# A change to a kernel

A Trainium2 kernel in Tile for eight cores. Each change is traced through the code before it is run; then its result is given, and at the end why.

## The inputs

From the reference program:

~~~python
D_MODEL = 1024
BATCH = 1
SEQ = 128
DEPTH = 1
DEC_BATCH = 1
DEC_SEQ = 128
PAST_LEN = 128
GRID_W = 64
D_MIX = D_MODEL
CONV_CH = D_MIX // 2
RWKV_DIM = D_MIX - CONV_CH
HEAD_DIM = 64
RWKV_HEADS = RWKV_DIM // HEAD_DIM
CONV_WIDTH = 31
DECAY_LORA = 64
ICLR_LORA = 64
GATE_LORA = 128
N_EXPERTS = 32
TOP_K = 4
D_FF = D_MODEL
SWIGLU_LIMIT = 7.0
SWIGLU_ALPHA = 1.702
ROUTE_BLOCK = 128
RMS_EPS = 1e-6
LN_EPS = 1e-5
GN_EPS = 64e-5
N_MOD = 6
IN_COLS = 2 * CONV_CH + 3 * RWKV_DIM
kernel_name = 'hybrid_conv_rwkv7_moe_diffusion_step'
~~~

The reference program's inputs, by name, type and shape, before any split over the cores:

~~~text
x_prompt: bfloat16 [1, 128, 1024]
x_sample: bfloat16 [1, 128, 1024]
state_wkv_fwd: bfloat16 [1, 1, 8, 64, 64]
state_wkv_bwd: bfloat16 [1, 1, 8, 64, 64]
c: bfloat16 [1, 1024]
c_ctx: bfloat16 [1024]
ada_w: bfloat16 [1, 1024, 6144]
ada_b: bfloat16 [1, 6144]
pre_mix_g: bfloat16 [1, 1024]
post_mix_g: bfloat16 [1, 1024]
pre_ffn_g: bfloat16 [1, 1024]
post_ffn_g: bfloat16 [1, 1024]
w_in: bfloat16 [1, 1024, 2560]
w_out: bfloat16 [1, 1024, 1024]
conv_w: bfloat16 [1, 31, 512]
conv_b: bfloat16 [1, 512]
conv_ln_g: bfloat16 [1, 512]
conv_ln_b: bfloat16 [1, 512]
rw_w0: bfloat16 [1, 2, 512]
rw_w1: bfloat16 [1, 2, 1024, 64]
rw_w2: bfloat16 [1, 2, 64, 512]
rw_a0: bfloat16 [1, 2, 512]
rw_a1: bfloat16 [1, 2, 1024, 64]
rw_a2: bfloat16 [1, 2, 64, 512]
rw_g1: bfloat16 [1, 1024, 128]
rw_g2: bfloat16 [1, 128, 512]
rw_k_k: bfloat16 [1, 512]
rw_k_a: bfloat16 [1, 512]
rw_r_k: bfloat16 [1, 8, 64]
rw_gn_g: bfloat16 [1, 512]
rw_gn_b: bfloat16 [1, 512]
router_w: bfloat16 [1, 1024, 32]
router_b: bfloat16 [1, 32]
w_gu: bfloat16 [1, 32, 1024, 2048]
b_gu: bfloat16 [1, 32, 2048]
w_down: bfloat16 [1, 32, 1024, 1024]
b_down: bfloat16 [1, 32, 1024]
~~~

## The kernel

This version passes the check below. Parts that the changes do not touch are left out, as marked.

~~~python
import numpy as np
import ml_dtypes
import concourse.bass as bass
import concourse.tile as tile
from concourse import mybir
F32 = mybir.dt.float32
BF = mybir.dt.bfloat16
AF = mybir.ActivationFunctionType
OP = mybir.AluOpType
ALL = ("core_a", "core_b", "hbm")
GROUPS = [list(range(8))]
CAP = 96
NPASS = (256 + CAP - 1) // CAP
DECAY = float(np.exp(-0.5))
# ... lines 15 to 35 left out
def kernel(tc, ins, outs):
    nc = tc.nc
    V, S, G, T = nc.vector, nc.scalar, nc.gpsimd, nc.tensor
    nc.scalar.preload_act_table_set("natural_log_exp_and_others")
    p = np.arange(128)
    ident = (p[:, None] == p[None, :])
# ... lines 42 to 44 left out
    selr = (p[:, None] % 16) == np.arange(32)[None, :]
# ... lines 46 to 50 left out
    iota = np.broadcast_to(np.arange(128)[None, :], (128, 128))
    parts = [("ident", ident), ("us", u_s), ("ui", u_i), ("ls", l_s), ("li", l_i), ("id64", id64),
             ("selr", selr), ("hb", hb), ("bo64", bo64), ("iota", iota), ("cols", cols)]
    off, blob = {}, []
    o = 0
    for n, a in parts:
        off[n] = (o, o + a.shape[1])
        o += a.shape[1]
        blob.append(a.astype(np.float32))
    ncst = o + (o % 2)
    blob = np.concatenate(blob + [np.zeros((128, ncst - o), np.float32)], 1).astype(ml_dtypes.bfloat16)
    cst_d = nc.inline_tensor(blob, name="cst")
    pid_sp = nc.sync.partition_id()
    pid_v = nc.vector.partition_id()
    pe = tc.sbuf_pool(name="pe", bufs=1)
    P = pe.__enter__()
# ... lines 67 to 74 stand in the diff
    onesf = P.tile([128, 128], F32, name="onesf")
    meanf = P.tile([128, 128], F32, name="meanf")
    hbf = P.tile([128, 128], F32, name="hbf")
    bgT = P.tile([128, 64], F32, name="bgT")
    bdn = P.tile([4, 1024], BF, name="bdn")
    epst = P.tile([128, 4], F32, name="epst")
    def C(n):
        return cst[:, off[n][0]:off[n][1]]
    V.memset(epst[:, 0:1], 1e-6)
    V.memset(epst[:, 1:2], 1e-5)
    V.memset(epst[:, 2:3], 64e-5)
    V.memset(epst[:, 3:4], 1e-24)
    tp = tc.sbuf_pool(name="trunk", bufs=1)
    W = tp.__enter__()
# ... lines 89 to 91 left out
    def ps(shape, dt=F32):
        cnt[0] += 1
        return PS.tile(shape, dt, name=f"ps{cnt[0]}", tag="ps")
    def w(name, shape, dt=F32, **k):
        return W.tile(shape, dt, name=name, **k)
    def vec(name, tag):
        return W.tile([128, 256], F32, name=name, tag=tag)
    dma = nc.sync.dma_start
    ada_v = ins["ada_w"][0].rearrange("(k p) n -> p k n", p=128)
    win_v = ins["w_in"][0].rearrange("(k p) (j c) -> p k j c", p=128, j=5)
    wts = P.tile([128, 8, 704], BF, name="wts", tag="g2a")
    lora = wts[:, :, 0:384].rearrange("p k (i n) -> p k i n", i=3)
    wpr = wts[:, :, 384:704].rearrange("p k (i n) -> p k i n", i=5)
    early = P.tile([128, 8192], BF, name="early", tag="g2b")
    xr_t = early[:, 0:2048].rearrange("p (q n) -> p q n", q=2)
    adaA = early[:, 2048:4096].rearrange("p (k n) -> p k n", k=8)
    adaB = early[:, 4096:8192].rearrange("p (k n) -> p k n", k=8)
    crow = w("crow", [16, 128], BF)
    rowsA = w("rowsA", [56, 128], BF)
    R_KK, R_KA, R_W0, R_A0, R_RK, R_CB, R_CW, R_POST, R_FFN, R_PFF, R_LG, R_LB = 0, 1, 2, 3, 4, 5, 6, 37, 45, 53, 61, 69
    NR1, NR2 = 37, 77
    rows = w("rows", [NR2, 128], BF)
    rows2 = w("rows2", [40, 128], BF)
    w2b = w("w2b", [128, 2, 64], BF)
    g2b = w("g2b", [128, 64], BF)
    gnr = w("gnr", [128, 2, 64], BF)
# ... lines 118 to 120 left out
    bgr = w("bgr", [64, 128], BF)
    xo = w("xo", [64, 1024], BF)
    G.memset(rows2[:], 0.0)
    G.memset(xo[:], 0.0)
    dma(out=crow[0:8, :], in_=ins["c_ctx"].rearrange("(k p) -> k p", p=128))
    dma(out=crow[8:16, :], in_=ins["c"][0].rearrange("(k p) -> k p", p=128))
    dma(out=cst[:], in_=cst_d[:])
    dma(out=adaA, in_=ada_v[:, :, bass.ds(pid_sp * 256, 256)])
    dma(out=rowsA[0:48, :], in_=ins["ada_b"][0].rearrange("(k p) -> k p", p=128))
    dma(out=rowsA[48:56, :], in_=ins["pre_mix_g"][0].rearrange("(k p) -> k p", p=128))
    for q, n in enumerate(("x_prompt", "x_sample")):
        dma(out=xr_t[:, q, :], in_=ins[n][0])
    for d in range(2):
        dma(out=lora[:, :, 0, d * 64:(d + 1) * 64], in_=ins["rw_w1"][0, d].rearrange("(k p) n -> p k n", p=128))
        dma(out=lora[:, :, 1, d * 64:(d + 1) * 64], in_=ins["rw_a1"][0, d].rearrange("(k p) n -> p k n", p=128))
    def wload(sl):
        dma(out=wpr[:, :, sl, :], in_=win_v[:, :, sl, bass.ds(pid_sp * 64, 64)])
    def dup(ap):
        return ap.unsqueeze(1).broadcast_to([ap.shape[0], 2, 64])
    def row2(r, n=1):
        return rows[r:r + n, :].rearrange("r (h c) -> r h c", h=2)
    dma(out=row2(R_KK), in_=dup(ins["rw_k_k"][0:1, :]))
    dma(out=row2(R_KA), in_=dup(ins["rw_k_a"][0:1, :]))
    dma(out=rows[R_W0:R_W0 + 1, :], in_=ins["rw_w0"][0].rearrange("h c -> (h c)").unsqueeze(0))
    dma(out=rows[R_A0:R_A0 + 1, :], in_=ins["rw_a0"][0].rearrange("h c -> (h c)").unsqueeze(0))
    wload(3)
    wload(2)
    dma(out=row2(R_RK), in_=dup(ins["rw_r_k"][0]))
    dma(out=row2(R_CB), in_=dup(ins["conv_b"][0:1, :]))
    dma(out=row2(R_CW, 31), in_=dup(ins["conv_w"][0]))
    dma(out=w2b[:, 0, :], in_=ins["rw_w2"][0].rearrange("h i c -> (h i) c"))
    dma(out=w2b[:, 1, :], in_=ins["rw_a2"][0].rearrange("h i c -> (h i) c"))
# ... lines 153 to 155 left out
    dma(out=lora[:, :, 2, :], in_=ins["rw_g1"][0].rearrange("(k p) n -> p k n", p=128))
    dma(out=s0r[:, 0, :], in_=ins["state_wkv_fwd"][0, 0, 0])
    dma(out=s0r[:, 1, :], in_=ins["state_wkv_bwd"][0, 0, 0])
    dma(out=g2b[:], in_=ins["rw_g2"][0])
    def load_gu(e, t, ks=range(8), k0=0):
        for k in ks:
            for hh in range(2):
                dma(out=t[:, k - k0, hh * 1024:(hh + 1) * 1024], in_=ins["w_gu"][0, e, k * 128:(k + 1) * 128, hh * 1024:(hh + 1) * 1024])
    def load_dn(e, t):
        for k in range(8):
            dma(out=t[:, k, :], in_=ins["w_down"][0, e, k * 128:(k + 1) * 128, :])
    for k in range(0, 8, 2):
        dma(out=adaB[:, k:k + 2], in_=ada_v[:, k:k + 2, bass.ds(pid_sp * 512 + 2048, 512)])
    dma(out=gnr[:, 0, :], in_=ins["rw_gn_g"][0:1, :].partition_broadcast(128))
    dma(out=gnr[:, 1, :], in_=ins["rw_gn_b"][0:1, :].partition_broadcast(128))
    load_gu(0, gu_t[0], range(0, 2))
    dma(out=rows2[24:32, 0:64], in_=ins["conv_ln_g"][0].rearrange("(k p) -> k p", p=64))
    dma(out=rows2[32:40, 0:64], in_=ins["conv_ln_b"][0].rearrange("(k p) -> k p", p=64))
    for r, n in ((0, "post_mix_g"), (8, "pre_ffn_g"), (16, "post_ffn_g")):
        dma(out=rows2[r:r + 8, :], in_=ins[n][0].rearrange("(k p) -> k p", p=128))
    load_gu(0, gu_t[0], range(2, 8))
    dma(out=rtw[:], in_=ins["router_w"][0].rearrange("(k p) n -> p k n", p=128))
    dma(out=rtb[:], in_=ins["router_b"][0:1, :].partition_broadcast(64))
    for q, n in enumerate(("x_prompt", "x_sample")):
        dma(out=xo[q * 32:q * 32 + 16, :], in_=ins[n][0, bass.ds(pid_sp * 16, 16), :])
    V.memset(onesf[:], 1.0)
    V.memset(meanf[:], 1.0 / 1024)
    V.tensor_copy(identf[:], C("ident"))
# ... lines 184 to 196 left out
    def mods(ada, nj, name):
        pm = ps([128, nj, 4])
        for j in range(nj):
            for k in range(8):
                T.matmul(pm[:, j, :], ada[:, k, j * 128:(j + 1) * 128], cs[:, k, :], start=(k == 0), stop=(k == 7))
        mo = w(name, [128, nj, 2])
        t = w(name + "t", [128, nj, 2])
        S.copy(t[:], pm[:, :, 0:2])
        V.tensor_tensor(mo[:], t[:], pm[:, :, 2:4], OP.add)
        return mo
    def gather(dst, src, pattern, stream):
        with tc.collective(replica_groups=GROUPS, shared_outs=[dst], sems=1, stream=stream) as cc:
            (recv,) = cc.sems
            cc.remote_dma_broadcast_einops(dst, src, remote_sem=recv, repeat=pattern)
            cc.wait_inc(recv, 16, acquire=[dst])
    def a2a(dst, src, pattern, stream):
        with tc.collective(replica_groups=GROUPS, shared_outs=[dst], sems=1, stream=stream) as cc:
            (recv,) = cc.sems
            cc.remote_dma_broadcast_einops(dst, src, remote_sem=recv, rearrange=pattern)
            cc.wait_inc(recv, 16, acquire=[dst])
# ... lines 217 to 221 left out
    fvA = w("fvA", [128, 56])
# ... lines 223 to 238 left out
            V.tensor_scalar(dg[:, a, q, :], C("ident"), rsp[:, a, q:q + 1], None, OP.mult)
# ... lines 240 to 262 left out
    fv = w("fv", [128, NR2])
# ... lines 264 to 276 left out
    g2f = w("g2f", [128, 64])
# ... lines 278 to 296 left out
    cdg = w("cdg", [128, 31, 64], BF)
# ... lines 298 to 320 left out
    def sigmoid(out, in_, nbias, tmp=None):
        t = out if tmp is None else tmp
        if nbias is None:
            S.activation(t, in_, AF.Exp, scale=-1.0)
        else:
            S.activation(t, in_, AF.Exp, scale=-1.0, bias=nbias)
        S.activation(t, t, AF.Ln, bias=1.0)
        S.activation(out, t, AF.Exp, scale=-1.0)
# ... lines 329 to 355 left out
    vt = w("vt", [128, 2, 64])
    S.copy(vt[:], p_v[:])
    p_c, p_g = proj_multi([lambda k: wts[:, k, 384:384 + 128], lambda k: lora[:, k, 2, :]])
    pcs = vec("pcs", "vN")
    S.copy(pcs[:], p_c[:])
    sg = vec("sg", "vO")
# ... lines 362 to 364 left out
    for q in range(2):
        qs = slice(q * 128, (q + 1) * 128)
        V.tensor_tensor_scan(cl[:, qs], ones1, lw[:, qs], 0.0, OP.mult, OP.add)
# ... lines 368 to 370 left out
    eh = w("eh", [128, 2])
    S.activation(eh[:], nht[:], AF.Exp, scale=-1.0)
    Y = vec("Y", "vI")
    for q in range(2):
        qs = slice(q * 128, (q + 1) * 128)
        V.tensor_scalar(Y[:, qs], cl[:, qs], nht[:, q:q + 1], sgn[:, 0:1], OP.add, OP.mult)
    gm = vec("gm", "vH")
    em = vec("em", "vB")
    V.scalar_tensor_tensor(gm[:], lw[:], sgn[:, 1:2], Y[:], OP.mult, OP.add)
    V.scalar_tensor_tensor(em[:], lw[:], sgn[:, 2:3], Y[:], OP.mult, OP.add)
    eG = gm
    eN = vec("eN", "vA")
    eE = em
    S.activation(eE[:], em[:], AF.Exp)
    S.activation(eN[:], gm[:], AF.Exp, scale=-1.0)
    S.activation(eG[:], gm[:], AF.Exp)
    kd = vec("kd", "vK")
    V.tensor_scalar(kd[:], av[:], col(R_KA), omka[:], OP.mult, OP.add)
    V.tensor_tensor(kd[:], kd[:], kf[:], OP.mult)
    ar = w("ar", [128, 2, 2, 128], tag="arT")
    def q3(t):
        return t[:].rearrange("p (q t) -> p q t", q=2)
    V.scalar_tensor_tensor(ar[:, :, 0, :], q3(kk), -1.0, q3(eE), OP.mult, OP.mult)
    bt = vec("bt", "vL")
    V.tensor_tensor(bt[:], kk[:], av[:], OP.mult)
    V.tensor_tensor(bt[:], bt[:], eN[:], OP.mult)
    kt = vec("kt", "vM")
    V.tensor_tensor(kt[:], kd[:], eN[:], OP.mult)
    V.tensor_tensor(ar[:, :, 1, :], q3(rf), q3(eG), OP.mult)
    rkd = vec("rkd", "vI")
    G.tensor_tensor(rkd[:], rf[:], kd[:], OP.mult)
    p_bc = ps([128, 2])
    for q in range(2):
        T.matmul(p_bc[:, q:q + 1], rkd[:, q * 128:(q + 1) * 128], rkc[:], start=True, stop=True)
    bc = w("bc", [128, 2])
    V.tensor_copy(bc[:], p_bc[:])
    ps0 = ps([128, 64], BF)
    T.transpose(ps0[:], s0r[:].rearrange("i d j -> i (d j)"), C("ident")[0:64, 0:64])
    s0s = w("s0s", [128, 64])
    V.tensor_scalar(s0s[:], ps0[:], eh[:, 1:2], None, OP.mult)
    s0b = w("s0b", [128, 2, 64])
    G.memset(s0b[:], 0.0)
    for h in range(2):
        hs = slice(h * 64, h * 64 + 64)
        G.tensor_copy(s0b[hs, h, :], s0s[hs, :])
    wo = P.tile([128, 8, 1024], BF, name="wo", tag="g2a")
    for i in range(2):
        v = ins["w_out"][0, i * 512:(i + 1) * 512, :].rearrange("(r p) n -> p r n", p=64)
        for r in range(0, 8, 2):
            dma(out=wo[i * 64:(i + 1) * 64, r:r + 2], in_=v[:, r:r + 2])
    dma(out=bgr[:], in_=ins["b_gu"][0].rearrange("e (m p) -> (e m) p", p=128))
    dma(out=bdn[:], in_=ins["b_down"][0])
    load_dn(0, dn_t[0])
    load_gu(1, gu_t[1])
    load_dn(1, dn_t[1])
    def bR(ap, n=8):
        return ap.unsqueeze(1).broadcast_to([ap.shape[0], n, ap.shape[1]])
    MT = w("MTt", [128, 2, 2, 2, 2, 128], tag="MT")
    slv = w("slvt", [128, 2048], tag="slv")
    TX = slv[:, 0:1024].rearrange("p (q a d x n) -> p q a d x n", q=2, a=2, d=2, x=2)
    PP = slv[:, 1024:1536].rearrange("p (q a d n) -> p q a d n", q=2, a=2, d=2)
    PD = slv[:, 1536:1792].rearrange("p (q d n) -> p q d n", q=2, d=2)
    Z = slv[:, 1792:2048].rearrange("p (q d n) -> p q d n", q=2, d=2)
    hb_ = [slice(0, 64), slice(64, 128)]
    for d in range(2):
        hs = hb_[d]
        pb = ps([128, 2, 2, 128])
        pA = ps([128, 2, 64])
        for q in range(2):
            T.matmul(pb[:, q].rearrange("p a t -> p (a t)"), bt[hs, q * 128:(q + 1) * 128], ar[hs, q].rearrange("p a t -> p (a t)"), start=True, stop=True)
        for q in range(2):
            for h in range(2):
                T.matmul(pA[hb_[h], q], ar[hs, q, 0, hb_[h]], bt[hs, q * 128 + h * 64:q * 128 + h * 64 + 64], start=True, stop=True)
        V.tensor_tensor(PD[:, :, d, :], pA[:], mdiag[:, d].unsqueeze(1).broadcast_to([128, 2, 64]), OP.mult)
        for q in range(2):
            V.tensor_tensor(MT[:, d, 0, q], pb[:, q], maskb[:, d], OP.mult)
    for d in range(2):
        hs = hb_[d]
        pk = ps([128, 2, 2, 128])
        for q in range(2):
            T.matmul(pk[:, q].rearrange("p a t -> p (a t)"), kt[hs, q * 128:(q + 1) * 128], ar[hs, q].rearrange("p a t -> p (a t)"), start=True, stop=True)
        for q in range(2):
            V.tensor_tensor(MT[:, d, 1, q], pk[:, q], maskb[:, d], OP.mult)
    for q in range(2):
        pz = ps([128, 2, 64])
        for d in range(2):
            if q == 1:
# ... lines 458 to 518 stand in the diff
            pb = [ps([128, 2, 3, 64]) for _ in range(2)]
            for d in range(2):
                for h in range(2):
                    r = hb_[h]
                    Pi = PD[r, q, d, :] if i == 0 else PP[r, q, a0, d, :]
                    Ti = MT[r, d, 0, q, 0, hb_[h]] if i == 0 else TX[r, q, a0, d, 0, :]
                    if i == 0:
                        T.matmul(pb[h][r, d, 0, :], Pi, Ti, start=True, stop=True)
# ... lines 527 to 532 left out
            for h in range(2):
                r = hb_[h]
                if i < 4:
                    S.copy(TX[r, q, a1, :, 0, :], pb[h][r, :, 0, :])
                if i < 5:
                    if h:
                        S.copy(PP[r, q, a1], pb[h][r, :, 2, :])
                    else:
                        V.tensor_copy(PP[r, q, a1], pb[h][r, :, 2, :])
                if i == 0:
                    for d in range(2):
                        V.tensor_tensor(TX[r, q, a1, d, 1, :], MT[r, d, 0, q, 0, hb_[h]], id64f[r], OP.add)
                else:
                    V.tensor_tensor(TX[r, q, a1, :, 1, :], pb[h][r, :, 1, :], TX[r, q, a0, :, 1, :], OP.add)
    U = w("U", [128, 2, 2, 64])
    def half(d, src, first):
        h = d if first else 1 - d
        r = hb_[h]
        pu = ps([128, 2, 64])
        for q in range(2):
            T.matmul(pu[r, q], TX[r, q, 0, d, 1, :], src[r, q, d, :], start=True, stop=True)
        if d:
            S.copy(U[r, :, d, :], pu[r])
        else:
            V.tensor_copy(U[r, :, d, :], pu[r])
    for d in range(2):
        half(d, Z, True)
    for d in range(2):
        r0, r1 = hb_[d], hb_[1 - d]
        pu = ps([128, 2, 64])
        for q in range(2):
            T.matmul(pu[r1, q], MT[r0, d, 0, q, 0, r1], U[r0, q, d, :], start=True, stop=True)
# ... lines 565 to 570 stand in the diff
    G.tensor_tensor(csq[:], cve[:], cve[:], OP.mult)
    V.tensor_reduce(st[:, 0, :], cve[:].rearrange("p r t -> p t r"), mybir.AxisListType.X, OP.add)
    V.tensor_reduce(st[:, 1, :], csq[:].rearrange("p r t -> p t r"), mybir.AxisListType.X, OP.add)
    p_st = ps([64, 64])
    T.matmul(p_st[:], onesf[0:64, 0:64], st[:].rearrange("p a t -> p (a t)"), start=True, stop=True)
    mu = w("mu", [64, 32])
    V.tensor_scalar(mu[:], p_st[:, 0:32], 1.0 / 512, None, OP.mult)
    mu2 = w("mu2", [64, 32])
    V.tensor_tensor(mu2[:], mu[:], mu[:], OP.mult)
    V.scalar_tensor_tensor(mu2[:], p_st[:, 32:64], 1.0 / 512, mu2[:], OP.mult, OP.subtract)
    V.tensor_scalar(mu2[:], mu2[:], 0.0, None, OP.max)
    S.activation(mu2[:], mu2[:], AF.Ln, bias=epst[0:64, 1:2])
    S.activation(mu2[:], mu2[:], AF.Exp, scale=-0.5)
    G.tensor_tensor(cve[:], cve[:], bR(mu[:]), OP.subtract)
    G.tensor_tensor(cve[:], cve[:], bR(mu2[:]), OP.mult)
    G.tensor_tensor(cve[:], cve[:], fv[0:64, R_LG:R_LG + 8].unsqueeze(2).broadcast_to([64, 8, 32]), OP.mult)
    G.tensor_tensor(cve[:], cve[:], fv[0:64, R_LB:R_LB + 8].unsqueeze(2).broadcast_to([64, 8, 32]), OP.add)
    sigmoid(csq[:], cve[:], None)
# ... lines 589 to 615 stand in the diff
    a2a(rwe[:], on[:].rearrange("p q i -> p (q i)"), "R (S t) f -> S (R t) f", "r")
    p_ot = ps([128, 128])
    T.transpose(p_ot[:], rwe[:], identf[:])
    for q in range(2):
# ... lines 620 to 651 stand in the diff
    for m in range(8):
        for r in range(8):
            for a in range(2):
                T.matmul(p_mx[:, m, :], wo[:, r, m * 128:(m + 1) * 128], mix_in[:, a, r, :],
                         start=(r == 0 and a == 0), stop=(r == 7 and a == 1))
    gu2a = P.tile([128, 4, 2048], BF, name="gu2a", tag="g2a")
    load_gu(2, gu2a, range(0, 4))
    def rms_bcast(src, name):
        sq = w(name + "sq", [128, 8, 32], tag="vA")
        S.activation(sq[:], src, AF.Square)
        s1 = w(name + "s1", [128, 32])
        V.tensor_reduce(s1[:], sq[:].rearrange("p c t -> p t c"), mybir.AxisListType.X, OP.add)
        pq = ps([128, 32])
        T.matmul(pq[:], meanf[:], s1[:], start=True, stop=True)
        rs = w(name + "rs", [128, 32])
        S.activation(rs[:], pq[:], AF.Ln, bias=epst[:, 0:1])
        S.activation(rs[:], rs[:], AF.Exp, scale=-0.5)
        return rs
    def b16(ap):
# ... lines 671 to 686 stand in the diff
    G.memset(h2p[:], 0.0)
    S.copy(h2p[:, 0, :, :, 0:16], h2[:])
    V.tensor_tensor(h2p[:, 1, :, :, 0:16], h2[:], h2p[:, 0, :, :, 0:16], OP.subtract)
    p_lg = ps([64, 32])
    for c in range(8):
        for a in range(2):
            T.matmul(p_lg[:], h2p[:, a, c].rearrange("p q t -> p (q t)"), rtw[:, c, :], start=(c == 0 and a == 0), stop=(c == 7 and a == 1))
# ... lines 694 to 700 stand in the diff
    V.max(m8[:], lg[:])
    nm = w("nm", [64, 1])
    V.tensor_scalar(nm[:], m8[:, 0:1], -1.0, None, OP.mult)
    ex = w("ex", [64, 32])
    S.activation(ex[:], lg[:], AF.Exp, bias=nm[:])
# ... lines 706 to 717 stand in the diff
        for h in range(2):
            V.tensor_copy(x4[:, 0, :, q * 2 + h, 0:16], x1[:, h * 4:h * 4 + 4, q, :])
            G.tensor_copy(x4[:, 1, :, q * 2 + h, :], gg2[:, h * 4:h * 4 + 4, q].unsqueeze(2).broadcast_to([128, 4, 32]))
    for i, dst in ((0, x1r), (1, ggr)):
        p_x = ps([128, 4, 128])
# ... lines 723 to 728 stand in the diff
    X = xp.__enter__()
    dn_t.append(X.tile([128, 8, 1024], BF, name="dn2"))
    load_dn(2, dn_t[2])
    gu_t.append(gu_t[0])
    dn_t.append(dn_t[0])
    py_p = tc.psum_pool(name="psY", bufs=1)
    PY = py_p.__enter__()
    pw_p = tc.psum_pool(name="psW", bufs=4)
    PW = pw_p.__enter__()
    def pw(shape, dt=F32):
        cnt[0] += 1
# ... lines 740 to 746 stand in the diff
    selc = X.tile([128, 2, 4], F32, name="selc")
    V.tensor_copy(selc[:], sel[:])
    onesb = X.tile([128, 128], BF, name="onesb")
    V.memset(onesb[:], 1.0)
    p_rk2 = pw([128, 3, 4])
    T.matmul(p_rk2[:, 0, :], C("us"), sel[:, 0, :], start=True, stop=True)
    T.matmul(p_rk2[:, 1, :], onesb[:], sel[:, 0, :], start=True, stop=False)
    T.matmul(p_rk2[:, 1, :], C("us"), sel[:, 1, :], start=False, stop=True)
    T.matmul(p_rk2[:, 2, :], onesb[:], sel[:, 0, :], start=True, stop=False)
    T.matmul(p_rk2[:, 2, :], onesb[:], sel[:, 1, :], start=False, stop=True)
    rk = X.tile([128, 3, 4], F32, name="rk")
    V.tensor_copy(rk[:], p_rk2[:])
    def select(j, Pt, e, val):
        for q in range(2):
            r = rk[:, q, e]
            if j:
                rt = X.tile([128, 1], F32, name=f"rt{j}", tag="rt", bufs=2)
                V.tensor_scalar(rt[:], r, float(j * CAP), None, OP.subtract)
                r = rt[:]
            V.tensor_scalar(Pt[:, q, :], C("iota")[:, 0:CAP], r, val[:, q, e], OP.is_equal, OP.mult)
    def gather_tokens(Pt, xge):
        for hh in range(2):
            pg = pw([128, 4, CAP])
            for c in range(4):
                cc_ = (hh * 4 + c) * 128
                for q in range(2):
                    T.matmul(pg[:, c, :], allpay[:, q, cc_:cc_ + 128], Pt[:, q, :], start=(q == 0), stop=(q == 1))
            if hh:
                V.tensor_copy(xge[:, 4:8, :], pg[:])
            else:
                S.copy(xge[:, 0:4, :], pg[:])
    def scatter_mat(Pt, pgte):
        p_pt = pw([CAP, 2, 128], BF)
        for q in range(2):
            T.transpose(p_pt[:, q, :], Pt[:, q, :], C("ident"))
        S.copy(pgte, p_pt[:])
    def expert(gu, dn, xge, Pt, pgte, bias, last, nm):
        act = X.tile([128, 8, CAP], BF, name=f"act{nm}", tag="act", bufs=2)
        for hf in range(2):
            pgl = [pw([128, 4, CAP]) for _ in range(2)]
            for gl in range(2):
                for mi in range(4):
                    m = gl * 8 + hf * 4 + mi
                    for k in range(8):
                        T.matmul(pgl[gl][:, mi, :], gu(k, m), xge[:, k, :], start=(k == 0), stop=(k == 7))
            g = X.tile([128, 4, CAP], BF, name=f"g{nm}{hf}", tag="g", bufs=2)
            l = X.tile([128, 4, CAP], BF, name=f"l{nm}{hf}", tag="l", bufs=2)
            sgm = X.tile([128, 4, CAP], BF, name=f"sgm{nm}{hf}", tag="sgm", bufs=2)
            V.tensor_tensor(g[:], pgl[0][:], bias(0, hf), OP.add)
            V.tensor_scalar(g[:], g[:], 7.0, None, OP.min)
            S.activation(sgm[:], g[:], AF.Sigmoid, scale=1.702)
            V.tensor_tensor(l[:], pgl[1][:], bias(1, hf), OP.add)
            V.tensor_scalar(l[:], l[:], 7.0, -7.0, OP.min, OP.max)
            V.scalar_tensor_tensor(l[:], l[:], 1.0, g[:], OP.add, OP.mult)
            V.tensor_tensor(act[:, hf * 4:hf * 4 + 4, :], l[:], sgm[:], OP.mult)
        scatter_mat(Pt, pgte)
        oe = X.tile([CAP, 1024], BF, name=f"oe{nm}", tag="oe", bufs=2)
        for h in range(2):
            pd = pw([CAP, 512])
            for k in range(8):
                T.matmul(pd[:], act[:, k, :], dn[:, k, h * 512:(h + 1) * 512], start=(k == 0), stop=(k == 7))
            if h:
                V.tensor_copy(oe[:, 512:1024], pd[:])
            else:
                S.copy(oe[:, 0:512], pd[:])
        for h in range(2):
            for q in range(2):
                T.matmul(y[q][h][:], pgte[:, q, :], oe[:, h * 512:(h + 1) * 512], start=False, stop=last)
    def slab(t):
        return lambda k, m: t[:, k, m * 128:(m + 1) * 128]
    gu_f = [slab(gu_t[0]), slab(gu_t[1]),
            lambda k, m: (gu2a if k < 4 else gu2b)[:, k % 4, m * 128:(m + 1) * 128], slab(gu_t[0])]
    dn_t.append(dn_t[0])
    Pm = X.tile([128, 4, 2, CAP], BF, name="Pm")
    Pg = X.tile([128, 4, 2, CAP], BF, name="Pg")
    xg = X.tile([128, 4, 8, CAP], BF, name="xg")
    pgt = X.tile([CAP, 4, 2, 128], BF, name="pgt")
    def one(t):
        return t.rearrange("p q (e o) -> p q e o", o=1)
    for e in range(4):
        select(0, Pm[:, e], slice(e, e + 1), selc)
        gather_tokens(Pm[:, e], xg[:, e])
    for e in range(4):
        select(0, Pg[:, e], slice(e, e + 1), gown)
    def bias_of(bt_, e0):
        def f(gl, hf):
            c0 = e0 + gl * 8 + hf * 4
            return bt_[:, c0:c0 + 4].unsqueeze(2).broadcast_to([128, 4, CAP])
        return f
    gob = X.tile([128, 2, 4], BF, name="gob")
    V.tensor_copy(gob[:], gown[:])
    p_go = pw([4, 2, 128], BF)
    for q in range(2):
        T.transpose(p_go[:, q, :], gob[:, q, :], C("ident"))
    goT = X.tile([4, 2, 128], BF, name="goT")
    S.copy(goT[:], p_go[:])
# ... lines 843 to 854 stand in the diff
        pgt2 = X.tile([CAP, 2, 128], BF, name="pgt2")
        Pm2 = X.tile([128, 2, CAP], BF, name="Pm2")
        bg2 = X.tile([128, 16], F32, name="bg2")
        with tc.For_i(0, 4) as ei:
            gsl = ins["w_gu"][0, bass.ds(ei, 1)].rearrange("e (k p) n -> p (e k) n", p=128)
            dsl = ins["w_down"][0, bass.ds(ei, 1)].rearrange("e (k p) n -> p (e k) n", p=128)
            for k in range(8):
                dma(out=gu_t[0][:, k, :], in_=gsl[:, k, :])
                dma(out=dn_t[0][:, k, :], in_=dsl[:, k, :])
            V.tensor_copy(bg2[:], bgT[:, bass.ds(ei * 16, 16)])
            for j in range(1, NPASS):
                select(j, Pm2, bass.ds(ei, 1), selc)
# ... lines 867 to 908 stand in the diff
~~~

## The check

Each version is built for the chip and then run in the instruction-level simulator with its race detector on. The run must end, and the outputs must be finite and agree with the reference within bounds. A version can fail by a data race, a semaphore race, a deadlock, NaN or inf, wrong values, a read of memory that it has not written, or a refusal by the build. The simulator fills memory that was never written with NaN and refuses most reads of bytes that still belong to an earlier tile. Tile gives a tile its slot at its first write; tiles of one tag take their slots in the order in which the code first writes them, while other ready work may be reordered; a deadlock over slots is found when the kernel is built. The race detector takes semaphore waits and drains, with what follows from them, as order. Queue order serves between TensorE's matmuls and transposes, except in the row-tile case below; on another engine it does not order a compute instruction's write after an earlier compute instruction's read, whatever the distance. It also counts as data races, when nothing orders them, two engines on one PSUM bank and 32-partition quadrant, reads included; two matmuls from different row tiles of one tiling mode into one bank and quadrant; and two Pool instructions in which different Q7 cores both read or both write the same 16 partitions, the cores being counted from each operand's start partition. A wait on an engine's compute instruction covers its earlier compute instructions. Most reads of SBUF or PSUM bytes last written under another tensor's name are refused, padding included.

## Change 1, to the kernel above

~~~diff
--- before.py
+++ after.py
@@ -67,8 +67,10 @@
     gu_t = [P.tile([128, 8, 2048], BF, name=f"gu{e}") for e in range(2)]
     dn_t = [P.tile([128, 8, 1024], BF, name=f"dn{e}") for e in range(2)]
     cst = P.tile([128, ncst], BF, name="cst")
-    pay = P.tile([64, 1056], BF, name="pay")
-    allpay = P.tile([128, 2, 1056], BF, name="allpay")
+    pay = P.tile([64, 1024], BF, name="pay")
+    payg = P.tile([64, 32], BF, name="payg")
+    allpay = P.tile([128, 2, 1024], BF, name="allpay")
+    allg = P.tile([128, 2, 32], BF, name="allg")
     x1r = P.tile([128, 512], F32, name="x1r")
     ggr = P.tile([128, 512], F32, name="ggr")
     identf = P.tile([128, 128], F32, name="identf")
@@ -458,61 +460,6 @@
                 T.matmul(pz[:, d], ar[:, 1, 0, :], s0b[:, d, :], start=True, stop=False)
             T.matmul(pz[:, d], MT[:, d, 1, q, 0, :], vt[:, q, :], start=(q == 0), stop=True)
         S.copy(Z[:, q], pz[:])
-    sgt = vec("sgt", "vP")
-    S.activation(sgt[0:64, :], pcs[64:128, :], AF.Exp, scale=-1.0)
-    S.activation(sgt[0:64, :], sgt[0:64, :], AF.Ln, bias=1.0)
-    S.activation(sgt[0:64, :], sgt[0:64, :], AF.Exp, scale=-1.0)
-    uf = W.tile([64, 256], F32, name="uf", tag="vA")
-    G.tensor_tensor(uf[:], pcs[0:64, :], sgt[0:64, :], OP.mult)
-    up = w("up", [128, 4, 94], BF)
-    G.memset(up[:], 0.0)
-    tl = w("tl", [64, 256], BF)
-    th = w("th", [64, 256], BF)
-    S.copy(th[:], uf[:])
-    V.tensor_tensor(tl[:], uf[:], th[:], OP.subtract)
-    for src, r in ((th, slice(0, 64)), (tl, slice(64, 128))):
-        G.tensor_copy(up[r, 0, 15:94], src[:, 0:79])
-        G.tensor_copy(up[r, 1, 0:79], src[:, 49:128])
-        G.tensor_copy(up[r, 2:4, 15:79], src[:, 128:256].rearrange("p (s t) -> p s t", s=2))
-    p_cv = ps([128, 4, 64])
-    for tp_ in range(31):
-        cs_ = slice((tp_ % 2) * 64, (tp_ % 2) * 64 + 64)
-        T.matmul(p_cv[cs_], cdg[:, tp_, :], up[:, :, tp_:tp_ + 64], start=(tp_ < 2), stop=(tp_ >= 29))
-    cvs = W.tile([64, 8, 2, 16], F32, name="cvs", tag="vB")
-    cvo = W.tile([64, 256], F32, name="cvo", tag="vC")
-    S.activation(cvo[:], p_cv[64:128].rearrange("p a b -> p (a b)"), AF.Identity, bias=fv[0:64, R_CB:R_CB + 1])
-    def qst(ap):
-        return ap.rearrange("p (q s t) -> p s q t", q=2, s=8)
-    V.tensor_tensor(cvs[:], qst(p_cv[0:64].rearrange("p a b -> p (a b)")), qst(cvo[:]), OP.add)
-    prow3 = ps([128, 40], BF)
-    T.transpose(prow3[:], rows2[:], C("ident")[0:40, 0:40])
-    V.tensor_copy(fv[:, NR1:NR2], prow3[:])
-    cve = w("cve", [64, 8, 32])
-    a2a(cve[:], cvs[:].rearrange("p s q t -> p (s q t)"), "R p (S t) -> S p R t", "c")
-    sigmoid(sg[:], sg[:], None)
-    p_gt = ps([128, 2, 64])
-    for q in range(2):
-        T.matmul(p_gt[:, q, :], sg[:, q * 128:(q + 1) * 128], g2f[:], start=True, stop=True)
-    gg = w("gg", [128, 2, 64])
-    gb = w("gb", [128, 2, 64])
-    V.tensor_tensor(gg[:], p_gt[:], gnr[:, 0, :].unsqueeze(1).broadcast_to([128, 2, 64]), OP.mult)
-    for q in range(2):
-        V.scalar_tensor_tensor(gb[:, q, :], vt[:, q, :], bc[:, q:q + 1], gnr[:, 1, :], OP.mult, OP.add)
-    V.tensor_tensor(gb[:], gb[:], p_gt[:], OP.mult)
-    mB = mods(adaB, 4, "mB")
-    mgr = w("mgr", [128, 8, 8])
-    gather(mgr[:], mB[:].rearrange("p j s -> p (j s)"), "R p f -> S p R f", "b")
-    mg = w("mg", [128, 4, 8, 2])
-    V.tensor_tensor(mg[:].rearrange("p j c s -> p (j c) s"), mgr[:].rearrange("p r (m s) -> p (r m) s", m=4),
-                    fvA[:, 16:48].unsqueeze(2).broadcast_to([128, 32, 2]), OP.add)
-    def fcol(r):
-        return fv[:, r:r + 8].unsqueeze(2).broadcast_to([128, 8, 2])
-    gg1 = w("gg1", [128, 8, 2])
-    V.tensor_tensor(gg1[:], mg[:, 0], fcol(R_POST), OP.mult)
-    gs2 = w("gs2", [128, 8, 2])
-    V.scalar_tensor_tensor(gs2[:], mg[:, 2], 1.0, fcol(R_FFN), OP.add, OP.mult)
-    gg2 = w("gg2", [128, 8, 2])
-    V.tensor_tensor(gg2[:], mg[:, 3], fcol(R_PFF), OP.mult)
     for i in range(6):
         for q in range(2):
             a0, a1 = i % 2, (i + 1) % 2
@@ -565,6 +512,77 @@
         V.tensor_tensor(Z[r1, :, d, :], Z[r1, :, d, :], pu[r1], OP.add)
     for d in range(2):
         half(d, Z, False)
+    sgt = vec("sgt", "vP")
+    S.activation(sgt[0:64, :], pcs[64:128, :], AF.Exp, scale=-1.0)
+    S.activation(sgt[0:64, :], sgt[0:64, :], AF.Ln, bias=1.0)
+    S.activation(sgt[0:64, :], sgt[0:64, :], AF.Exp, scale=-1.0)
+    uf = W.tile([64, 256], F32, name="uf", tag="vA")
+    G.tensor_tensor(uf[:], pcs[0:64, :], sgt[0:64, :], OP.mult)
+    up = w("up", [128, 4, 94], BF)
+    G.memset(up[:], 0.0)
+    tl = w("tl", [64, 256], BF)
+    th = w("th", [64, 256], BF)
+    S.copy(th[:], uf[:])
+    V.tensor_tensor(tl[:], uf[:], th[:], OP.subtract)
+    for src, r in ((th, slice(0, 64)), (tl, slice(64, 128))):
+        G.tensor_copy(up[r, 0, 15:94], src[:, 0:79])
+        G.tensor_copy(up[r, 1, 0:79], src[:, 49:128])
+        G.tensor_copy(up[r, 2:4, 15:79], src[:, 128:256].rearrange("p (s t) -> p s t", s=2))
+    p_cv = ps([128, 4, 64])
+    for tp_ in range(31):
+        cs_ = slice((tp_ % 2) * 64, (tp_ % 2) * 64 + 64)
+        T.matmul(p_cv[cs_], cdg[:, tp_, :], up[:, :, tp_:tp_ + 64], start=(tp_ < 2), stop=(tp_ >= 29))
+    cvs = W.tile([64, 8, 2, 16], F32, name="cvs", tag="vB")
+    cvo = W.tile([64, 256], F32, name="cvo", tag="vC")
+    S.activation(cvo[:], p_cv[64:128].rearrange("p a b -> p (a b)"), AF.Identity, bias=fv[0:64, R_CB:R_CB + 1])
+    def qst(ap):
+        return ap.rearrange("p (q s t) -> p s q t", q=2, s=8)
+    V.tensor_tensor(cvs[:], qst(p_cv[0:64].rearrange("p a b -> p (a b)")), qst(cvo[:]), OP.add)
+    prow3 = ps([128, 40], BF)
+    T.transpose(prow3[:], rows2[:], C("ident")[0:40, 0:40])
+    V.tensor_copy(fv[:, NR1:NR2], prow3[:])
+    cve = w("cve", [64, 8, 32])
+    a2a(cve[:], cvs[:].rearrange("p s q t -> p (s q t)"), "R p (S t) -> S p R t", "c")
+    sigmoid(sg[:], sg[:], None)
+    p_gt = ps([128, 2, 64])
+    for q in range(2):
+        T.matmul(p_gt[:, q, :], sg[:, q * 128:(q + 1) * 128], g2f[:], start=True, stop=True)
+    gg = w("gg", [128, 2, 64])
+    gb = w("gb", [128, 2, 64])
+    V.tensor_tensor(gg[:], p_gt[:], gnr[:, 0, :].unsqueeze(1).broadcast_to([128, 2, 64]), OP.mult)
+    for q in range(2):
+        V.scalar_tensor_tensor(gb[:, q, :], vt[:, q, :], bc[:, q:q + 1], gnr[:, 1, :], OP.mult, OP.add)
+    V.tensor_tensor(gb[:], gb[:], p_gt[:], OP.mult)
+    mB = mods(adaB, 4, "mB")
+    mgr = w("mgr", [128, 8, 8])
+    gather(mgr[:], mB[:].rearrange("p j s -> p (j s)"), "R p f -> S p R f", "b")
+    mg = w("mg", [128, 4, 8, 2])
+    V.tensor_tensor(mg[:].rearrange("p j c s -> p (j c) s"), mgr[:].rearrange("p r (m s) -> p (r m) s", m=4),
+                    fvA[:, 16:48].unsqueeze(2).broadcast_to([128, 32, 2]), OP.add)
+    def fcol(r):
+        return fv[:, r:r + 8].unsqueeze(2).broadcast_to([128, 8, 2])
+    gg1 = w("gg1", [128, 8, 2])
+    V.tensor_tensor(gg1[:], mg[:, 0], fcol(R_POST), OP.mult)
+    gs2 = w("gs2", [128, 8, 2])
+    V.scalar_tensor_tensor(gs2[:], mg[:, 2], 1.0, fcol(R_FFN), OP.add, OP.mult)
+    gg2 = w("gg2", [128, 8, 2])
+    V.tensor_tensor(gg2[:], mg[:, 3], fcol(R_PFF), OP.mult)
+    po_pre = w("po_pre", [128, 2, 64])
+    p_pre = ps([128, 2, 64])
+    for q in range(2):
+        T.matmul(p_pre[:, q], MT[:, 0, 1, q, 1, :], vt[:, q, :], start=True, stop=False)
+        T.matmul(p_pre[:, q], MT[:, 1, 1, q, 1, :], vt[:, q, :], start=False, stop=(q == 0))
+        if q == 1:
+            T.matmul(p_pre[:, q], ar[:, 1, 1, :], s0s[:], start=False, stop=True)
+    S.copy(po_pre[:], p_pre[:])
+    p_xo = ps([128, 8, 64], BF)
+    for c in range(8):
+        T.transpose(p_xo[:, c, :], xo[:, c * 128:(c + 1) * 128], C("ident")[0:64, 0:64])
+    xoT = W.tile([128, 8, 2, 16], F32, name="xoT", tag="vG")
+    V.tensor_copy(xoT[:], p_xo[:].rearrange("p c (q t) -> p c q t", q=2)[:, :, :, 0:16])
+    p_bg = ps([128, 64], BF)
+    T.transpose(p_bg[:], bgr[:], C("ident")[0:64, 0:64])
+    V.tensor_copy(bgT[:], p_bg[:])
     mix_in = w("mix_in", [128, 2, 8, 32], BF)
     st = w("st", [64, 2, 32])
     csq = W.tile([64, 8, 32], F32, name="csq", tag="vD")
@@ -589,27 +607,23 @@
     G.tensor_tensor(cve[:], cve[:], csq[:], OP.mult)
     S.copy(mix_in[0:64, 0], cve[:])
     G.tensor_tensor(mix_in[0:64, 1], cve[:], mix_in[0:64, 0], OP.subtract)
-    po = []
-    for q in range(2):
-        po_q = ps([128, 64])
-        T.matmul(po_q[:], MT[:, 0, 1, q, 1, :], vt[:, q, :], start=True, stop=False)
-        T.matmul(po_q[:], MT[:, 1, 1, q, 1, :], vt[:, q, :], start=False, stop=False)
-        if q == 1:
-            T.matmul(po_q[:], ar[:, 1, 1, :], s0s[:], start=False, stop=False)
+    p_u = ps([128, 2, 64])
+    for q in range(2):
         for d in range(2):
-            T.matmul(po_q[:], MT[:, d, 0, q, 1, :], U[:, q, d, :], start=False, stop=(d == 1))
-        po.append(po_q)
+            T.matmul(p_u[:, q], MT[:, d, 0, q, 1, :], U[:, q, d, :], start=(d == 0), stop=(d == 1))
+    po = w("po", [128, 2, 64])
+    V.tensor_tensor(po[:], p_u[:], po_pre[:], OP.add)
     bns = w("bns", [128, 2, 6])
     mv = w("mv", [128, 2, 2])
     for q in range(2):
-        V.bn_stats(bns[:, q, :], po[q][:])
+        V.bn_stats(bns[:, q, :], po[:, q, :])
         V.bn_aggr(mv[:, q, :], bns[:, q, :])
     grs = w("grs", [128, 2])
     S.activation(grs[:], mv[:, :, 1], AF.Ln, bias=epst[:, 2:3])
     S.activation(grs[:], grs[:], AF.Exp, scale=-0.5)
     on = w("on", [128, 2, 64])
     for q in range(2):
-        V.tensor_scalar(on[:, q, :], po[q][:], mv[:, q, 0:1], grs[:, q:q + 1], OP.subtract, OP.mult)
+        V.tensor_scalar(on[:, q, :], po[:, q, :], mv[:, q, 0:1], grs[:, q:q + 1], OP.subtract, OP.mult)
     V.tensor_tensor(on[:], on[:], gg[:], OP.mult)
     V.tensor_tensor(on[:], on[:], gb[:], OP.add)
     rwe = w("rwe", [128, 128])
@@ -620,32 +634,6 @@
         src = p_ot[q * 64:(q + 1) * 64, :].rearrange("p (r t) -> p r t", r=8)
         S.copy(mix_in[64:128, 0, :, q * 16:(q + 1) * 16], src)
         V.tensor_tensor(mix_in[64:128, 1, :, q * 16:(q + 1) * 16], src, mix_in[64:128, 0, :, q * 16:(q + 1) * 16], OP.subtract)
-    fs = w("fs", [128, 2, 128], tag="vE")
-    V.tensor_scalar(fs[:, 0, :], bt[:, 0:128], eh[:, 0:1], None, OP.mult)
-    V.tensor_scalar(fs[:, 1, :], kt[:, 0:128], eh[:, 0:1], None, OP.mult)
-    p_fs = ps([128, 2, 128])
-    for i in range(2):
-        T.transpose(p_fs[:, i, :], fs[:, i, :], identf[:])
-    fst = w("fst", [128, 2, 128], tag="vF")
-    S.copy(fst[:], p_fs[:])
-    p_sf = ps([64, 2, 64])
-    for d in range(2):
-        T.matmul(p_sf[:, d, :], U[:, 0, d, :], fst[:, 0, d * 64:(d + 1) * 64], start=True, stop=False)
-        T.matmul(p_sf[:, d, :], vt[:, 0, :], fst[:, 1, d * 64:(d + 1) * 64], start=False, stop=True)
-    sfo = w("sfo", [64, 128], BF)
-    S.copy(sfo[:], p_sf[:].rearrange("p d j -> p (d j)"))
-    sfg = w("sfg", [64, 8, 128], BF, tag="slv")
-    gather(sfg[:], sfo[:], "R p f -> S p R f", "s")
-    for d in range(2):
-        nc.scalar.dma_start(out=outs[2 + d][0, 0].rearrange("h i j -> i h j"), in_=sfg[:, :, d * 64:(d + 1) * 64])
-    p_xo = ps([128, 8, 64], BF)
-    for c in range(8):
-        T.transpose(p_xo[:, c, :], xo[:, c * 128:(c + 1) * 128], C("ident")[0:64, 0:64])
-    xoT = W.tile([128, 8, 2, 16], F32, name="xoT", tag="vG")
-    V.tensor_copy(xoT[:], p_xo[:].rearrange("p c (q t) -> p c q t", q=2)[:, :, :, 0:16])
-    p_bg = ps([128, 64], BF)
-    T.transpose(p_bg[:], bgr[:], C("ident")[0:64, 0:64])
-    V.tensor_copy(bgT[:], p_bg[:])
     gu2b = P.tile([128, 4, 2048], BF, name="gu2b", tag="g2b")
     load_gu(2, gu2b, range(4, 8), 4)
     p_mx = ps([128, 8, 32])
@@ -671,16 +659,16 @@
         return ap.unsqueeze(3).broadcast_to([128, 8, 2, 16])
     def cqt(ap):
         return ap.rearrange("p c (q t) -> p c q t", q=2)
-    rs1 = rms_bcast(p_mx[:], "r1")
     x1 = W.tile([128, 8, 2, 16], F32, name="x1", tag="vH")
     x1f = x1[:].rearrange("p c q t -> p c (q t)")
     V.tensor_tensor(x1[:], cqt(p_mx[:]), b16(gg1[:]), OP.mult)
+    rs1 = rms_bcast(p_mx[:], "r1")
     V.tensor_tensor(x1f, x1f, bR(rs1[:]), OP.mult)
     V.tensor_tensor(x1[:], x1[:], xoT[:], OP.add)
-    rs2 = rms_bcast(x1f, "r2")
     h2 = w("h2", [128, 8, 2, 16], tag="vB")
     h2f = h2[:].rearrange("p c q t -> p c (q t)")
     V.tensor_tensor(h2[:], x1[:], b16(gs2[:]), OP.mult)
+    rs2 = rms_bcast(x1f, "r2")
     V.tensor_tensor(h2f, h2f, bR(rs2[:]), OP.mult)
     V.tensor_tensor(h2[:], h2[:], b16(mg[:, 1]), OP.add)
     h2p = w("h2p", [128, 2, 8, 2, 32], BF, tag="arT")
@@ -694,7 +682,8 @@
     p_ht = ps([64, 8, 128], BF)
     for c in range(8):
         T.transpose(p_ht[:, c, :], h2p[:, 0, c].rearrange("p q t -> p (q t)"), C("ident"))
-    S.copy(pay[:, 0:1024], p_ht[:].rearrange("p c d -> p (c d)"))
+    S.copy(pay[:, 0:512], p_ht[:, 0:4].rearrange("p c d -> p (c d)"))
+    V.tensor_copy(pay[:, 512:1024], p_ht[:, 4:8].rearrange("p c d -> p (c d)"))
     lg = w("lg", [64, 32])
     V.tensor_tensor(lg[:], p_lg[:], rtb[:], OP.add)
     m8 = w("m8", [64, 8])
@@ -706,12 +695,15 @@
     gs = w("gs", [64, 1])
     V.scalar_tensor_tensor(ex[:], lg[:], m8[:, 3:4], ex[:], OP.is_ge, OP.mult, accum_out=gs[:])
     V.reciprocal(gs[:], gs[:])
-    V.tensor_scalar(pay[:, 1024:1056], ex[:], gs[:], None, OP.mult)
-    with tc.collective(replica_groups=GROUPS, shared_outs=[allpay[:]], sems=1, stream="p") as cc:
-        (recv,) = cc.sems
-        for q in range(2):
-            cc.remote_dma_broadcast_einops(allpay[:, q, :], pay[q * 32:q * 32 + 16, :], remote_sem=recv, repeat="R t f -> S (R t) f")
-        cc.wait_inc(recv, 32, acquire=[allpay[:]])
+    V.tensor_scalar(payg[:], ex[:], gs[:], None, OP.mult)
+    with tc.collective(replica_groups=GROUPS, shared_outs=[allpay[:], allg[:]], sems=2, stream="p") as cc:
+        r1, r2 = cc.sems
+        for q in range(2):
+            cc.remote_dma_broadcast_einops(allpay[:, q, :], pay[q * 32:q * 32 + 16, :], remote_sem=r1, repeat="R t f -> S (R t) f")
+        for q in range(2):
+            cc.remote_dma_broadcast_einops(allg[:, q, :], payg[q * 32:q * 32 + 16, :], remote_sem=r2, repeat="R t f -> S (R t) f")
+        cc.wait_inc(r2, 32, acquire=[allg[:]])
+        cc.wait_inc(r1, 32, acquire=[allpay[:]])
     x4 = w("x4", [128, 2, 4, 4, 32], tag="cdg")
     G.memset(x4[:], 0.0)
     for q in range(2):
@@ -723,6 +715,22 @@
         for c in range(4):
             T.transpose(p_x[:, c, :], x4[:, i, c].rearrange("p g t -> p (g t)"), identf[:])
         S.copy(dst[:], p_x[:].rearrange("p c d -> p (c d)"))
+    fs = w("fs", [128, 2, 128], tag="vE")
+    V.tensor_scalar(fs[:, 0, :], bt[:, 0:128], eh[:, 0:1], None, OP.mult)
+    V.tensor_scalar(fs[:, 1, :], kt[:, 0:128], eh[:, 0:1], None, OP.mult)
+    p_fs = ps([128, 2, 128])
+    for i in range(2):
+        T.transpose(p_fs[:, i, :], fs[:, i, :], identf[:])
+    fst = w("fst", [128, 2, 128], tag="vF")
+    S.copy(fst[:], p_fs[:])
+    p_sf = ps([64, 2, 64])
+    for d in range(2):
+        T.matmul(p_sf[:, d, :], U[:, 0, d, :], fst[:, 0, d * 64:(d + 1) * 64], start=True, stop=False)
+        T.matmul(p_sf[:, d, :], vt[:, 0, :], fst[:, 1, d * 64:(d + 1) * 64], start=False, stop=True)
+    sfo = w("sfo", [64, 128], BF)
+    S.copy(sfo[:], p_sf[:].rearrange("p d j -> p (d j)"))
+    sfg = P.tile([64, 8, 128], BF, name="sfg")
+    gather(sfg[:], sfo[:], "R p f -> S p R f", "s")
     psp.__exit__(None, None, None)
     tp.__exit__(None, None, None)
     xp = tc.sbuf_pool(name="exp", bufs=1, reuse_waits="tile")
@@ -740,7 +748,7 @@
         return PW.tile(shape, dt, name=f"pw{cnt[0]}", tag="pw")
     y = [[PY.tile([128, 512], F32, name=f"y{q}{h}") for h in range(2)] for q in range(2)]
     gown = X.tile([128, 2, 4], F32, name="gown")
-    gall = allpay[:, :, 1024:1056]
+    gall = allg
     V.tensor_copy(gown[:], gall[:, :, bass.ds(pid_v * 4, 4)])
     sel = X.tile([128, 2, 4], BF, name="sel")
     V.tensor_scalar(sel[:], gown[:], 0.0, None, OP.is_gt)
@@ -843,12 +851,55 @@
     for q in range(2):
         for h in range(2):
             T.matmul(y[q][h][:], goT[:, q, :], bdn[:, h * 512:(h + 1) * 512], start=True, stop=False)
-    ovf = X.tile([128, 4], F32, name="ovf")
-    V.tensor_scalar(ovf[:], rk[:, 2, :], float(CAP), 0.0, OP.subtract, OP.max)
+    for e in range(4):
+        if e == 3:
+            load_gu(3, gu_t[0])
+            load_dn(3, dn_t[0])
+        expert(gu_f[e], dn_t[e], xg[:, e], Pg[:, e], pgt[:, e], bias_of(bgT, e * 16), e == 3, f"{e}")
+    S.preload_act_table_set("natural_log_exp_and_others")
+    sel32 = X.tile([128, 2, 32], BF, name="sel32")
+    V.tensor_scalar(sel32[:], allg[:], 0.0, None, OP.is_gt)
+    p_cn = pw([128, 32])
+    for q in range(2):
+        T.matmul(p_cn[:], onesb[:], sel32[:, q, :], start=(q == 0), stop=(q == 1))
     ovs = X.tile([128, 1], F32, name="ovs")
-    V.tensor_reduce(ovs[:], ovf[:], mybir.AxisListType.X, OP.add)
+    V.tensor_reduce(ovs[:], p_cn[:], mybir.AxisListType.X, OP.max)
+    V.tensor_scalar(ovs[:], ovs[:], float(CAP), 0.0, OP.subtract, OP.max)
     ovi = X.tile([128, 1], mybir.dt.int32, name="ovi")
     V.tensor_copy(ovi[:], ovs[:])
+    def combine(nm):
+        yb = X.tile([128, 2, 1024], BF, name="yb" + nm)
+        for q in range(2):
+            V.tensor_copy(yb[:, q, 0:512], y[q][0][:])
+            S.copy(yb[:, q, 512:1024], y[q][1][:])
+        yr = X.tile([128, 2, 1024], BF, name="yr" + nm)
+        a2a(yr[:].rearrange("p q f -> p (q f)"), yb[:].rearrange("p q f -> p (q f)"), "R (S t) f -> S (R t) f", "y" + nm)
+        p_y = pw([128, 512])
+        for q in range(2):
+            for h in range(2):
+                g4 = q * 2 + h
+                T.matmul(p_y[g4 * 32:g4 * 32 + 32, :], C("selr"), yr[:, q, h * 512:(h + 1) * 512], start=True, stop=True)
+        ysq = X.tile([128, 512], BF, name="ysq" + nm)
+        sy = X.tile([128, 1], F32, name="sy" + nm)
+        S.activation(ysq[:], p_y[:], AF.Square, accum_out=sy[:])
+        p_sy = pw([128, 1])
+        T.matmul(p_sy[:], hbf[:], sy[:], start=True, stop=True)
+        S.activation(sy[:], p_sy[:], AF.Ln, scale=1.0 / 1024, bias=epst[:, 0:1])
+        S.activation(sy[:], sy[:], AF.Exp, scale=-0.5)
+        fo = X.tile([128, 512], F32, name="fo" + nm)
+        V.scalar_tensor_tensor(fo[:], p_y[:], sy[:], ggr[:], OP.mult, OP.mult)
+        fob = X.tile([128, 512], BF, name="fob" + nm)
+        V.tensor_tensor(fob[:], fo[:], x1r[:], OP.add)
+        fg = X.tile([128, 8, 512], BF, name="fg" + nm)
+        gather(fg[:], fob[:], "R p f -> S p R f", "f" + nm)
+        for q in range(2):
+            for h in range(2):
+                g4 = q * 2 + h
+                eng = nc.sync if h else nc.scalar
+                eng.dma_start(out=outs[q][0].rearrange("(r t) d -> t r d", t=16)[:, :, h * 512:(h + 1) * 512], in_=fg[g4 * 32:g4 * 32 + 16, :, :])
+    combine("")
+    for d in range(2):
+        dma(out=outs[2 + d][0, 0].rearrange("h i j -> i h j"), in_=sfg[:, :, d * 64:(d + 1) * 64])
     nov = nc.values_load(ovi[0:1, 0:1], min_val=0, max_val=1024)
     with tc.If(nov > 0):
         xg2 = X.tile([128, 8, CAP], BF, name="xg2")
@@ -867,42 +918,6 @@
                 gather_tokens(Pm2, xg2)
                 select(j, Pm2, bass.ds(ei, 1), gown)
                 expert(slab(gu_t[0]), dn_t[0], xg2, Pm2, pgt2[:], bias_of(bg2, 0), True, f"o{j}")
-        load_gu(0, gu_t[0])
-        load_dn(0, dn_t[0])
-    for e in range(4):
-        if e == 3:
-            load_gu(3, gu_t[0])
-            load_dn(3, dn_t[0])
-        expert(gu_f[e], dn_t[e], xg[:, e], Pg[:, e], pgt[:, e], bias_of(bgT, e * 16), e == 3, f"{e}")
-    S.preload_act_table_set("natural_log_exp_and_others")
-    yb = X.tile([128, 2, 1024], BF, name="yb")
-    for q in range(2):
-        V.tensor_copy(yb[:, q, 0:512], y[q][0][:])
-        S.copy(yb[:, q, 512:1024], y[q][1][:])
-    yr = X.tile([128, 2, 1024], BF, name="yr")
-    a2a(yr[:].rearrange("p q f -> p (q f)"), yb[:].rearrange("p q f -> p (q f)"), "R (S t) f -> S (R t) f", "y")
-    p_y = pw([128, 512])
-    for q in range(2):
-        for h in range(2):
-            g4 = q * 2 + h
-            T.matmul(p_y[g4 * 32:g4 * 32 + 32, :], C("selr"), yr[:, q, h * 512:(h + 1) * 512], start=True, stop=True)
-    ysq = X.tile([128, 512], BF, name="ysq")
-    sy = X.tile([128, 1], F32, name="sy")
-    S.activation(ysq[:], p_y[:], AF.Square, accum_out=sy[:])
-    p_sy = pw([128, 1])
-    T.matmul(p_sy[:], hbf[:], sy[:], start=True, stop=True)
-    S.activation(sy[:], p_sy[:], AF.Ln, scale=1.0 / 1024, bias=epst[:, 0:1])
-    S.activation(sy[:], sy[:], AF.Exp, scale=-0.5)
-    fo = X.tile([128, 512], F32, name="fo")
-    V.scalar_tensor_tensor(fo[:], p_y[:], sy[:], ggr[:], OP.mult, OP.mult)
-    fob = X.tile([128, 512], BF, name="fob")
-    V.tensor_tensor(fob[:], fo[:], x1r[:], OP.add)
-    fg = X.tile([128, 8, 512], BF, name="fg")
-    gather(fg[:], fob[:], "R p f -> S p R f", "f")
-    for q in range(2):
-        for h in range(2):
-            g4 = q * 2 + h
-            eng = nc.sync if h else nc.scalar
-            eng.dma_start(out=outs[q][0].rearrange("(r t) d -> t r d", t=16)[:, :, h * 512:(h + 1) * 512], in_=fg[g4 * 32:g4 * 32 + 16, :, :])
+        combine("2")
     for c_ in (pw_p, py_p, xp, pe):
         c_.__exit__(None, None, None)
~~~

### Trace

1. Hunks, in order.
 - `pay`/`allpay` shrink to 1024 columns; `payg [64,32]` and `allg [128,2,32]` are new in pool `P`.
 - The conv, gate and `mods(adaB…)` block moves behind the Neumann loop and `half`. New `p_pre`/`po_pre`; `p_xo` and `p_bg` come earlier.
 - The two `po_q` tiles become `p_u`, added to `po_pre` in SBUF tile `po`.
 - The state block (`fs`, `p_sf`, `sfo`, `sfg`) moves behind the payload gather; `sfg` goes from W tag `slv` to pool `P`.
 - `x1` and `h2` products are issued before `rms_bcast`.
 - The `pay` copy is split over two engines; the payload collective uses two semaphores.
 - `gall = allg`.
 - Experts run before the overflow; `ovs` comes from all 32 experts; `combine(nm)` is a function called with `""` and, inside `tc.If`, with `"2"`.

2. PSUM bits of `p_pre` and `p_u`. Each `[128,2,64]` F32 tile is 512 bytes, in one bank. For `p_pre`, q=0 runs `start=True`, then `stop=(q == 0)`. q=1 runs start, middle, and stop with `s0s`. The Trainium skill's PSUM page says `first_mm` clears bits over the whole bank, not data; q=0 is finished before q=1 starts, so its sum stays. `p_u` runs d=0 start, d=1 stop for each q, also one group at a time. The total equals the old five-matmul chain. Closed.

3. Are `po_pre`'s inputs ready? `MT[:, 0/1, 1, q, 1]` was written by the `pk` multiplies, while `vt`, `ar` and `s0s` were written earlier. `po` is written whole by `V.tensor_tensor(po[:], p_u[:], po_pre[:], OP.add)`, one PSUM input and one SBUF input, before `bn_stats` reads it. Closed by that line.

4. Tags of the moved block. `vA` goes `eN`, `uf`, then `r1sq`; `vB` goes `em`, `cvs`, `h2`; `vG` gets `xoT` before `x1` reads it. `eN` is last read by the `kt` product and `eE` by `ar`, both before the move. No later tile of a tag is needed to release an earlier one in the printed lines. `bt`, `kt`, `eh`, `U` and `vt` live longer for the state block; whether an unseen tile takes `vL` or `vM` stands in left-out lines, all earlier than this point in the listing.

5. The `pay` split. Columns 0:512 come from ScalarE and 512:1024 from VectorE, both reading `p_ht`, 8×128×2 = 2048 bytes, one bank. Can the reads collide? The tile framework serializes two engines on one bank of a tensor, so they are ordered. `payg` is written on all 64 rows before rows 0:16 and 32:48 are sent. Closed.

6. Semaphores in stream "p". Two sends carry `remote_sem=r1` and two carry `remote_sem=r2`, each adding 16 on arrival. `wait_inc(r2, 32, …)` and `wait_inc(r1, 32, …)` therefore each need both sends of their own semaphore; 16 from one cannot meet 32. Separate semaphores separate the counts.

7. Overflow decision. `sel32` reads `allg`, acquired above; `p_cn` sums 256 tokens with `onesb` for each of 32 experts, so each row holds the same counts. The `OP.max` reduction minus 96 gives the same `nov` on every core. The cores then agree on entering `combine("2")` and its two collectives. That answers a possible hang over a collective inside the `If`.

8. Accumulation after the main experts. `expert(..., e == 3, ...)` issues `stop=True`; the overflow then writes `y` with `start=False`. The PSUM page says `last_mm` behaves as 0, and bits stay until another first matmul in that bank. Closed for values.

9. Space. `combine` names its tiles `"yb" + nm`, and so on, with no `tag`. Do the second call's tiles share slots with the first? The listing itself shows that distinct names without a tag get distinct slots: `gu0` and `gu1` come from one expression in a `bufs=1` pool and hold two experts at once. So `yb2`, `yr2`, `ysq2`, `sy2`, `fo2`, `fob2` and `fg2` are further slots. Per partition they take 4096 + 4096 + 1024 + 4 + 2048 + 1024 + 8192 = 20484 bytes.

10. Pool `P`, bytes per partition.
 - `gu` 65536, `dn` 32768, `g2a` 16384, `g2b` 16384: 131072.
 - `pay` 2048, `payg` 64, `allpay` 4096, `allg` 128, `sfg` 2048: 139456.
 - `x1r`, `ggr` 4096, and four 512-byte tiles: 145600.
 - `bgT` 256, `bdn` 2048, `epst` 16: 147920.
 - `cst` has at least `ident`, `us`, `iota` and `selr`, 416 columns, 832 bytes: 148752 at the least.

11. Pool `X`, open while `P` is open.
 - `dn2` 16384; `selc`, `gown`, `sel`, `onesb`, `rk`, `rt` 392: 16776.
 - `act` 3072, `g`/`l`/`sgm` 4608, `oe` 4096: 28552.
 - `Pm`, `Pg` 3072, `xg` 6144, `pgt` 2048, `gob` and `goT` 528: 40344.
 - `sel32`, `ovs`, `ovi` 136: 40480.
 - First `combine` 20484: 60964.
 - `xg2`, `pgt2`, `Pm2`, `bg2` 2496: 63460.
 - Second `combine` 20484: 83944.

12. Sum: 148752 + 83944 = 232696 bytes. The Trainium skill's SBUF page gives 224 KiB = 229376 active and about 208 KiB = 212992 usable. The sum is 19704 over the usable size and 3320 over the whole partition, before padding. Does the same count admit the passing version? There `sfg` sat in W (−2048), `X` lacked the second `combine` and `sel32` but had `ovf`, about 63348; the minimum sum is 146704 + 63348 = 210052, under 212992. The count agrees with that version's pass. Closing the trunk pool does not help, since W is not in the sum, and both `P` and `X` are closed only at the end.

13. Weighing. The numeric and ordering places close; the second output writes in the `If` repeat the same regions and need only tracked order. The SBUF excess does not depend on a schedule or on whether the branch is taken, because slots are laid out at build time. The expected first failure is a refusal for lack of space in pool `exp`; the remaining doubt is whether the allocator could overlay the two `combine` sets.

Verdict before the run: the build refuses it (chance of passing: 12 in 100).

### Result

The version was refused by the build.

~~~text
ValueError: Not enough space for pool "exp" with 82.1875 kb per partition, max_allocated=0 in MemoryType.SB. There was 61.15625 kb per partition left
Pool allocated at kernel.py:830
~~~

## Trying a fix

Steps 9, 11 and 13 found it: pool "exp" needs 82.1875 kb, or 84160 bytes; 61.15625 kb, or 62624, were left. Untagged `combine` tiles cost 20512 padded bytes twice. Sharing their slots still leaves 1024 bytes over, so `fo` must also take dead `yb`'s slot.

~~~diff
--- before.py
+++ after.py
@@ -869,9 +869,9 @@
     V.tensor_copy(ovi[:], ovs[:])
     def combine(nm):
-        yb = X.tile([128, 2, 1024], BF, name="yb" + nm)
+        yb = X.tile([128, 2, 1024], BF, name="yb" + nm, tag="yb")
         for q in range(2):
             V.tensor_copy(yb[:, q, 0:512], y[q][0][:])
             S.copy(yb[:, q, 512:1024], y[q][1][:])
-        yr = X.tile([128, 2, 1024], BF, name="yr" + nm)
+        yr = X.tile([128, 2, 1024], BF, name="yr" + nm, tag="yr")
         a2a(yr[:].rearrange("p q f -> p (q f)"), yb[:].rearrange("p q f -> p (q f)"), "R (S t) f -> S (R t) f", "y" + nm)
         p_y = pw([128, 512])
@@ -880,6 +880,6 @@
                 g4 = q * 2 + h
                 T.matmul(p_y[g4 * 32:g4 * 32 + 32, :], C("selr"), yr[:, q, h * 512:(h + 1) * 512], start=True, stop=True)
-        ysq = X.tile([128, 512], BF, name="ysq" + nm)
-        sy = X.tile([128, 1], F32, name="sy" + nm)
+        ysq = X.tile([128, 512], BF, name="ysq" + nm, tag="ysq")
+        sy = X.tile([128, 1], F32, name="sy" + nm, tag="sy")
         S.activation(ysq[:], p_y[:], AF.Square, accum_out=sy[:])
         p_sy = pw([128, 1])
@@ -887,9 +887,9 @@
         S.activation(sy[:], p_sy[:], AF.Ln, scale=1.0 / 1024, bias=epst[:, 0:1])
         S.activation(sy[:], sy[:], AF.Exp, scale=-0.5)
-        fo = X.tile([128, 512], F32, name="fo" + nm)
+        fo = X.tile([128, 512], F32, name="fo" + nm, tag="yb")
         V.scalar_tensor_tensor(fo[:], p_y[:], sy[:], ggr[:], OP.mult, OP.mult)
-        fob = X.tile([128, 512], BF, name="fob" + nm)
+        fob = X.tile([128, 512], BF, name="fob" + nm, tag="fob")
         V.tensor_tensor(fob[:], fo[:], x1r[:], OP.add)
-        fg = X.tile([128, 8, 512], BF, name="fg" + nm)
+        fg = X.tile([128, 8, 512], BF, name="fg" + nm, tag="fg")
         gather(fg[:], fob[:], "R p f -> S p R f", "f" + nm)
         for q in range(2):
~~~

The need falls to 84160 - 20512 - 2048 = 61600 bytes against 62624, so the pool fits. Tag `yb` is written in the order `yb`, `fo`, `yb2`, `fo2`, and each earlier tile is finished without the later one, so no slot cycle arises. Every reused tile is written whole. The remaining risk is the reuse of `yr` and `fg` by collectives inside the `If`, or a fault there that the space refusal hid. Chance of passing: 66 in 100.

The patched version passed the check.

The run confirms that the pool fits and that the version which reuses the `yr` and `fg` slots inside the `If` passes the check; nothing printed shows whether the check's inputs enter the `If`, and the patched version was not run on a chip. The patch cures the space fault for the check. It gives up separate buffers: `combine("2")` waits for the first call's tiles, and `fo` waits for `yb`'s send. That `fo` "must also take dead `yb`'s slot" is too strict: by the same count, `fo` in the slot of `yr`, which is dead after the `p_y` matmuls, saves the same 2048 bytes; this was not run.

## Why change 1 failed

The deciding rule is that tiles of one tag share `bufs` slots, while tiles of different names without a tag each get their own, whether or not the branch that uses them is taken. It is consistent with the message's exact figure and with the run of the patched version. Before the change the combine code stood once, so a missing tag cost nothing, and `sfg` lay in the trunk pool, which is closed before `exp` opens. The excess is 84160 - 62624 = 21536 bytes: the second set of `combine` tiles makes 20512 of it, and the other 1024 are less than the 2048 that `sfg` now takes in `P`.

On a chip. The build refuses this version, so no program exists and nothing reaches a chip.

The trace in hindsight. The forecast before the run of change 1 was right. Steps 9 to 12 decided it: every term in steps 9 and 11 recounts, and 83944 needs only 216 bytes of padding to meet the message. Step 10 rested on left-out lines for `cst` but called its figure a minimum. Step 2 is false in "The total equals the old five-matmul chain": for q=0 the old chain had four matmuls, and five only for q=1; the sums still agree. Step 4 partly rests on left-out lines for `vL` and `vM`. The doubt in step 13, whether the allocator "could overlay the two `combine` sets", is settled: it did not until tags were given. The other closings were not run in the failing version, since the build refused it; the patched version, which leaves those lines as they were, passed the check.

To carry over. When a block becomes a function called twice with the suffix in each tile's name, count its untagged tiles once per call, times the pool's `bufs`, conditional arms included, and add the padding of small tiles.
